# A change to a kernel

A Trainium2 kernel in raw Bass. Each change is traced through the code before it is run; then its result is given, and at the end why.

## The inputs

From the reference program:

~~~python
D_MODEL = 1024
BATCH = 1
SEQ = 512
DEPTH = 1
N_MEM = 256
D_MIX = D_MODEL
D_HYENA = D_MIX // 2
HYENA_GROUPS = 8
HYENA_ORDER = 2
D_MLSTM = D_MIX - D_HYENA
MLSTM_HEADS = 4
MLSTM_HEAD_DIM = D_MLSTM // MLSTM_HEADS
MLSTM_CHUNK = 64
FILTER_BANDS = 16
FILTER_EMB = 1 + 2 * FILTER_BANDS
FILTER_HIDDEN = 64
FILTER_DIRS = 2
FILTER_CH = HYENA_ORDER * FILTER_DIRS * D_HYENA
FILTER_OUT_SCALE = 0.05
DECAY_TARGET = 1e-2
SHORT_DECAY_PCT = 0.3
LONG_DECAY_PCT = 1.5
XATTN_HEADS = 4
XATTN_HEAD_DIM = D_MODEL // XATTN_HEADS
D_FF = 4 * D_MODEL
EPS = 1e-6
HY_COLS = (HYENA_ORDER + 1) * D_HYENA
ML_QK_COLS = 2 * D_MLSTM
ML_GATE_COLS = 4 * MLSTM_HEADS
D_IN_PROJ = HY_COLS + ML_QK_COLS + 2 * D_MLSTM + ML_GATE_COLS
CHUNK = 64
CONV_WIDTH = D_MODEL
CONV_GROUPS = 16
CONV_K = 3
LRU_WIDTH = D_MODEL
LRU_HEADS = 16
LRU_HEAD_DIM = LRU_WIDTH // LRU_HEADS
LRU_CONV_K = 4
LRU_C = 8.0
D_FF_2 = ((-(-8 * D_MODEL // 3)) + 255) // 256 * 256
RMS_EPS = 1e-6
def setup_inputs(seed=0):
    out = dict(first_inputs(seed))
    for name, value in second_inputs(seed + 1).items():
        if name != "x":
            out[name + "_2"] = value
    return out
def setup_inputs(seed=0):
    import zlib
    import numpy as np
    out = dict(_drawn_inputs(seed))
    spreads = {}
    factors = {'hy_filt_freq1': 8.0,
     'hy_filt_freq2': 8.0,
     'hy_norm_g': 4.124,
     'ml_conv_b': 4.245,
     'ml_norm_g': 3.862,
     'norm_x_g': 8.0,
     'norm_mem_g': 8.0,
     'norm_ff_g': 2.793,
     'lru_ba_2': 24.096,
     'lru_bx_2': 8.0,
     'gate_bias_2': 8.0,
     'ln2_g_2': 4.804}
    for name, (base, spread) in spreads.items():
        noise = np.random.default_rng([zlib.crc32(name.encode()), seed]).standard_normal(out[name].shape)
        drawn = base * np.exp(spread * noise) if base else spread * noise
        out[name] = jnp.asarray(drawn.astype(out[name].dtype))
    for name, factor in factors.items():
        out[name] = (out[name] * factor).astype(out[name].dtype)
    return out
~~~

## The kernel

This version passes the check below. Parts that the changes do not touch are left out, as marked.

~~~python
import math
from contextlib import ExitStack
import numpy as np
import concourse.bass as bass
from concourse import mybir
F32 = mybir.dt.float32
F32R = mybir.dt.float32r
ALU = mybir.AluOpType
ACT = mybir.ActivationFunctionType
AX = mybir.AxisListType
P = 128
T = 512
TT = T // P
HALF = T // 2
D = 1024
KT = D // P
MEM = 256
# ... lines 18 to 24 stand in the diff
S_GATE = S_SPEC + N_SPEC
S_QK = S_GATE + N_GATE
S_Z = S_QK + N_QK
S_HY = S_Z + N_Z
S_WOUT = S_HY + 2 * N_HY + N_KV
# ... lines 30 to 32 left out
S_IN = S_FF + N_FF
# ... lines 34 to 40 left out
K_BANKS = (3, 4, 3, 4, 3, 1, 3, 1)
E_GATE = 0
E_QK = E_GATE + N_GATE
E_Z = E_QK + N_QK
E_WOUT = E_Z + N_Z
E_WQ = E_WOUT + N_SQ
E_XO = E_WQ + N_SQ
E_FF = E_XO + N_SQ
E_IN = E_FF + N_FF
E_MG = E_IN
# ... lines 51 to 56 stand in the diff
FFN_CHUNKS = (8, 8, 6)
COLUMNS = (("mix_g", 8), ("tc0", 12), ("tc1", 12), ("tc2", 12), ("tcb", 12), ("qc0", 8), ("qc1", 8), ("qc2", 8),
           ("qcb", 8), ("gate_b", 4), ("x_g", 8), ("mem_g", 8), ("ff_g", 8), ("fin_g", 8), ("ln1_g", 8),
           ("ca0", 8), ("ca1", 8), ("ca2", 8), ("cb0", 8), ("cb1", 8), ("cb2", 8), ("cb3", 8), ("cbb", 8),
           ("ba", 8), ("bx", 8), ("lam", 8), ("gba", 8), ("gbb", 8), ("ln2_g", 8), ("fin2_g", 8),
           ("hy_g", 4), ("ml_g", 4), ("fb1", 1), ("fr1", 1), ("fb2", 1), ("fr2", 1), ("sgn", 1), ("rate", 16), ("gain2", 8))
# ... lines 63 to 67 left out
NCOL = 304
assert _n <= NCOL
KB = 1024
# ... lines 71 to 77 left out
        self.eng, self.sem, self.n, self.off = eng, sem, 0, 0
# ... lines 79 to 85 left out
class _ChainLoop:
    def __init__(self, chain, times, per):
        self.chain, self.times, self.per = chain, times, per
# ... lines 89 to 94 left out
    def __exit__(self, *exc):
# ... lines 96 to 99 left out
        c.n = self.n0 + self.per * self.times
        return self.cm.__exit__(*exc)
def build(nc, A, out):
    ctx = ExitStack()
    with ctx:
        def at(name, cols, offset, dt=F32):
            return nc.alloc_sbuf_tensor_at("m_" + name, [P, cols], dt, offset=SBUF0 + offset)
        def sem(name):
            return ctx.enter_context(nc.semaphore(name))
        raw = at("raw", RING * STRIP, 0)
        w_lo = at("w_lo", RING * STRIP, 0, F32R)
        w_hi = at("w_hi", RING * STRIP, 16 * KB, F32R)
        h = at("h", KT * T, 96 * KB)
        XH = at("XH", KT * T, 64 * KB, F32R)
        XL = at("XL", KT * T, 80 * KB, F32R)
        YH = at("YH", KT * T, 160 * KB + 128, F32R)
        YL = at("YL", KT * T, 176 * KB + 128, F32R)
        YM = at("YM", 4 * T, 32 * KB, F32R)
        x_in = at("x_in", KT * T, 136 * KB + 128)
        sqx = at("sqx", KT * T, 96 * KB)
        taps = [at("taps0", 16 * T // 2, 32 * KB, F32R), at("taps1", 12 * T, 96 * KB, F32R),
                at("taps2", 8 * T, 136 * KB + 128, F32R), at("taps3", 2 * T, 188 * KB + 128, F32R),
# ... lines 122 to 128 stand in the diff
        red = at("red", T, 179 * KB + 128)
        xs = at("xs", 2 * T, 184 * KB + 128)
        Hc = at("Hc", 2 * TT * T, 152 * KB + 128)
        Hs = at("Hs", 2 * TT * T, 168 * KB + 128)
        HB = at("HB", 2 * T, 184 * KB + 128)
        TM = at("TM", 16 * T, 96 * KB)
# ... lines 135 to 157 left out
        NH = at("NH", KT * MEM, 48 * KB, F32R)
        NL = at("NL", KT * MEM, 56 * KB, F32R)
        K = at("K", KT * MEM, 80 * KB)
        V = at("V", 2 * D, 152 * KB + 128)
        OL = at("OL", KT * T, 48 * KB, F32R)
        Q = at("Q", KT * T, 136 * KB)
        PR = at("PR", 2 * TT * MEM, 112 * KB)
        PT = at("PT", 4 * T, 120 * KB)
# ... lines 166 to 184 left out
        small = 192 * KB
        const = at("const", NCOL + 4 * P, small + 256)
        sums = at("sums", 16, small + 256 + (NCOL + 4 * P) * 4)
        ident = const[:, NCOL:NCOL + P]
        ones = const[:, NCOL + P:NCOL + 2 * P]
        tri = [const[:, NCOL + 2 * P:NCOL + 3 * P], const[:, NCOL + 3 * P:NCOL + 4 * P]]
        rstd = at("rstd", T, small + 7712)
# ... lines 192 to 197 stand in the diff
        def dcol(name, k):
            return const[:, bass.ds(k + COL[name], 1)]
        ps = ctx.enter_context(nc.psum_tensor("ps", [P, 8, T], F32))
        def tile(buf, k):
            return buf[:, k * T:(k + 1) * T]
        def tap_pair(half, k):
            n = k * 2 + half
            at0 = (0, 4, 10, 14, 15, 16)
            home = next(i for i in range(5) if n < at0[i + 1])
            return taps[home][:, (n - at0[home]) * 2 * T:(n - at0[home] + 1) * 2 * T]
        def tap(kind, half, k):
            return tap_pair(half, k)[:, kind * T:(kind + 1) * T]
        def dtile(buf, k):
            return buf[:, bass.ds(k * T, T)]
        def f(ap):
            return ap.bitcast(F32)
        landed = [sem(f"landed{i}") for i in range(RING)]
        hi_ready = sem("hi_ready")
        lo_ready = sem("lo_ready")
        pe_done = sem("pe_done")
# ... lines 218 to 229 left out
        achain = sem("achain")
        f_hid = sem("f_hid")
        f_arg = sem("f_arg")
        f_zero = sem("f_zero")
        f_neg = sem("f_neg")
# ... lines 235 to 245 left out
        spec_out = sem("spec_out")
        f_sin = sem("f_sin")
        f_tap = sem("f_tap")
# ... lines 249 to 254 stand in the diff
        norm_two = sem("norm_two")
        norm_rstd = sem("norm_rstd")
        x_ready = sem("x_ready")
# ... lines 258 to 342 left out
        def weights(n, tt=None):
# ... lines 344 to 350 left out
        def _(sp):
# ... lines 352 to 367 left out
            with sp.Fori(0, full) as i:
                for u in range(RING):
                    sp.wait_ge(pe_done, i * RING + u + 1)
# ... lines 371 to 373 left out
            for u in range(rest):
                n = RING + full * RING + u
                sp.wait_ge(pe_done, n - RING + 1)
# ... lines 377 to 382 left out
        def _(pool):
            def low(slot):
                for part in range(2):
                    c = slice(slot * STRIP + part * (STRIP // 2), slot * STRIP + (part + 1) * (STRIP // 2))
                    nc.gpsimd.tensor_tensor(w_lo[:, c], raw[:, c], f(w_hi[:, c]), ALU.subtract).then_inc(lo_ready, 1)
            def lows(first, end):
                full, rest = divmod(end - first, RING)
                if full:
                    with pool.Fori(0, full) as i:
                        for u in range(RING):
                            pool.wait_ge(hi_ready, i * RING + (first + u + 1))
# ... lines 394 to 397 left out
            def product_low(o, j):
                pool.wait_ge(q_hi, o * TT + j + 1)
                b = (j % 2) * 2
                nc.gpsimd.tensor_tensor(QL[:, 2 * j * T:(2 * j + 2) * T], qs[:, b * T:(b + 2) * T],
                                        f(QH[:, 2 * j * T:(2 * j + 2) * T]), ALU.subtract).then_inc(p_ready, 1)
# ... lines 403 to 414 left out
        def _(pe):
            def three(dst, slot, k, xh, xl, first, last):
                c = slice(slot * STRIP + k * P, slot * STRIP + (k + 1) * P)
                pe.matmul(dst, w_hi[:, c], xh, start=first, stop=False)
                pe.matmul(dst, w_hi[:, c], xl, start=False, stop=False)
                return pe.matmul(dst, w_lo[:, c], xh, start=False, stop=last)
            def strip(n, slot, bank, xh, xl, kt=KT, taken=None, needs=None, counts=None, width=T):
                pe.wait_ge(lo_ready, (n + 1) * 2)
                if taken is not None:
                    pe.wait_ge(evac, taken)
                if needs is not None:
                    pe.wait_ge(*needs)
                for k in range(kt):
                    if counts is not None:
                        pe.wait_ge(counts[0], counts[1] + (k + 1))
                    mm = three(ps[:, bank, 0:width], slot, k, xh[:, k * width:(k + 1) * width],
                               xl[:, k * width:(k + 1) * width], k == 0, k == kt - 1)
                mm.then_inc(pe_done, 1)
            def square(s_first, e_first, xh, xl, ready=None, second=None):
                for u in range(N_SQ):
                    strip(s_first + u, (s_first + u) % RING, u % 4, xh, xl, taken=e_first + u - 3,
# ... lines 436 to 438 left out
            def norm(n):
                pe.wait_ge(norm_sum, n)
                pe.matmul(ps[:, 7, :], ones, acc[:], start=True, stop=True).then_inc(norm_all, 1)
            def unit(q):
# ... lines 443 to 448 stand in the diff
                elif q == 2:
# ... lines 450 to 456 stand in the diff
                                   start=True, stop=not at_zero)
                    if at_zero:
                        pe.wait_ge(ld_skip, 16)
                        pe.matmul(ps[:, b, :], ident[0:1, :], skip[0:1, o * T:(o + 1) * T], start=False, stop=True)
                mm.then_inc(f_tap, 1)
            def vo_strip(n, units):
                i, slot = n % 4, n % RING
                pe.wait_ge(lo_ready, (n + 1) * 2)
                if n == 4:
                    pe.wait_ge(f_sd, 2)
                for tt in range(TT):
                    for kk in range(2):
# ... lines 469 to 471 left out
                        a = slice(k * T + tt * P, k * T + (tt + 1) * P)
                        c = slice(slot * STRIP + kk * T, slot * STRIP + (kk + 1) * T)
                        dst = ps[:, n // 4 * 4 + tt, :]
                        pe.matmul(dst, XH[:, a], w_hi[:, c], start=(k == 0), stop=False)
                        pe.matmul(dst, XL[:, a], w_hi[:, c], start=False, stop=False)
                        mm = pe.matmul(dst, XH[:, a], w_lo[:, c], start=False, stop=(k == KT - 1))
                    if tt == TT - 1:
                        mm.then_inc(pe_done, 1)
# ... lines 480 to 482 left out
            pe.matmul(ps[0:64, 4, :], feat[0:33, T:T + 64], feat[0:33, 0:T], start=True, stop=True).then_inc(f_hid, 1)
            vo_strip(0, {})
            pe.wait_ge(f_sin, 1)
            pe.matmul(ps[:, 5, :], feat[0:64, T + 64:T + 192], hid[0:64, :], start=True, stop=True).then_inc(f_hid, 1)
# ... lines 487 to 490 left out
            for tt in range(TT):
                mm = pe.matmul(ps[:, 6, tt:tt + 1], acc[:, tt * P:(tt + 1) * P], ones[:, 0:1], start=True, stop=True)
            mm.then_inc(x_cols, 1)
            vo_strip(3, {1: 0, 3: 1})
            vo_strip(4, {2: 2, 3: 3})
            vo_strip(5, {1: 4, 3: 5})
# ... lines 497 to 520 stand in the diff
                      taken=E_GATE + u - 2 if u >= 3 else None, needs=(spec_out, N_SPEC) if u in (1, 2) else None)
            def transposed(bank, b):
                for tt in range(TT):
                    mm = pe.transpose(ps[:, bank, tt * P:(tt + 1) * P], cbuf[:, b * T + tt * P:b * T + (tt + 1) * P],
                                      ident)
                return mm
            def z_turn(m):
                pe.wait_ge(z_conv, m + 1)
                if m:
                    pe.wait_ge(z_kept, m)
                else:
                    pe.wait_ge(vo_kept, N_VO)
                transposed(4, 0).then_inc(z_turned, 1)
            def blocks(first, end):
                for b in range(first, end):
                    m, k = divmod(b, KT)
                    n = S_Z + m
                    if k == 0:
                        pe.wait_ge(lo_ready, (n + 1) * 2)
# ... lines 540 to 542 left out
                    mm = three(ps[:, 3 - m % 2, :], n % RING, k, tile(XH, k), tile(XL, k), k == 0, k == KT - 1)
                    if k == KT - 1:
                        mm.then_inc(pe_done, 1)
            blocks(0, BLOCKS_FIRST)
            pe.wait_ge(g_rows, 1)
            for q, src in enumerate((gA, gE)):
                if q:
                    pe.wait_ge(g_em, 1)
                for d in range(2):
                    for tt in range(TT):
                        c = q * 32 + (d * TT + tt) * 4
                        mm = pe.transpose(ps[:, 7, c:c + 4], src[0:4, d * T + tt * P:d * T + (tt + 1) * P],
                                          ident[0:4, 0:4])
            mm.then_inc(g_cols, 1)
            pe.wait_ge(qk_free, N_QK + 2)
# ... lines 558 to 564 left out
            def outputs(unit):
# ... lines 566 to 571 left out
                for tt in range(TT):
                    js = range(tt, TT) if d else range(tt + 1)
                    for j in js:
                        v = (hd * TT + j) * (P + 1)
                        mm = pe.matmul(ps[:, 6 + tt // 2, (tt % 2) * 256:(tt % 2) * 256 + P + 1],
                                       weights(unit * TT + j, tt), VX[:, v:v + P + 1],
                                       start=(j == js[0]), stop=(j == js[-1]))
                mm.then_inc(m_out, 1)
# ... lines 580 to 594 left out
            def back(first, count0):
                for q in range(4):
# ... lines 597 to 599 left out
                    for tt in range(TT):
                        c = (first + q) * T + tt * P
                        mm = pe.transpose(ps[:, b, tt * P:(tt + 1) * P], TM[:, c:c + P], ident)
                    mm.then_inc(y_back, 1)
            def keys(i):
                n = K_STRIPS[i]
                pe.wait_ge(lo_ready, (n + 1) * 2)
                if i == 1:
                    pe.wait_ge(z_kept, N_Z)
# ... lines 609 to 612 left out
                for k in range(KT):
                    c = slice(k * MEM, (k + 1) * MEM)
                    mm = three(ps[:, K_BANKS[i], 0:MEM], n % RING, k, NH[:, c], NL[:, c],
                               k == 0, k == KT - 1)
                mm.then_inc(pe_done, 1)
            def values(i):
                n, b = V_STRIPS[i], i // 4 * 2
                pe.wait_ge(lo_ready, (n + 1) * 2)
                if i % 4 == 0:
                    pe.wait_ge(z_used, 14 + i // 4 * 2)
                for mt in range(2):
                    for kk in range(2):
# ... lines 625 to 629 left out
                        mm = pe.matmul(ps[:, b + mt, :], NH[:, a], w_lo[:, c], start=False, stop=(k == KT - 1))
                mm.then_inc(pe_done, 1)
            def forward(o, j):
                n = HY_STRIPS[o][j // 2]
                pe.wait_ge(lo_ready, (n + 1) * 2)
                for part in range(2):
# ... lines 636 to 642 left out
                    half = (part + j // 2) % 2
                    for k in range(2):
                        mm = three(ps[:, b, :], n % RING, (j % 2) * 4 + part * 2 + k,
                                   tile(ZH, k * 2 + half), tile(ZL, k * 2 + half), k == 0, k == 1)
                    mm.then_inc(pe_done if part and j % 2 else freq, 1)
            def inverse(o, j):
                n = HY_STRIPS[o][2 + j // 2]
                pe.wait_ge(lo_ready, (n + 1) * 2)
# ... lines 651 to 660 left out
                for part in range(2):
                    half = (part + j // 2) % 2
                    for k in range(2):
                        mm = three(ps[:, 4 + half * 2 + k, :], n % RING, (j % 2) * 4 + part * 2 + k,
                                   tile(QH, 2 * j + part), tile(QL, 2 * j + part), j == 0, j == 3)
                if j % 2:
                    mm.then_inc(pe_done, 1)
# ... lines 668 to 693 left out
            def wout_part(u, ks):
                for k in ks:
                    mm = three(ps[:, u % 4, :], (S_WOUT + u) % RING, k, tile(XH, k), tile(XL if k >= 4 else YM, k),
                               k == 4, k == 3)
                return mm
            for u in range(4):
                pe.wait_ge(lo_ready, (S_WOUT + u + 1) * 2)
# ... lines 701 to 706 left out
            for k in range(4):
                pe.wait_ge(mixed, 4 + k + 1)
                mm = wout_part(0, (k,))
            mm.then_inc(pe_done, 1)
            for u in range(1, N_SQ):
                if u >= 4:
                    pe.wait_ge(lo_ready, (S_WOUT + u + 1) * 2)
# ... lines 714 to 717 left out
            def scores(hd):
# ... lines 719 to 724 left out
                for tt in range(TT):
                    for dt in range(2):
                        c = 2 * hd + dt
                        mm = pe.matmul(ps[:, (1 - hd % 2) * 6 + tt // 2, (tt % 2) * MEM:(tt % 2 + 1) * MEM],
                                       Q[:, c * T + tt * P:c * T + (tt + 1) * P], K[:, c * MEM:(c + 1) * MEM],
                                       start=(dt == 0), stop=(dt == 1))
                    mm.then_inc(s_done, 1)
            def turned(hd):
# ... lines 733 to 735 left out
                for mt in range(2):
                    for tt in range(TT):
                        c = (hd % 2) * TT * MEM + tt * MEM + mt * P
                        mm = pe.transpose(ps[:, 2 + mt, tt * P:(tt + 1) * P], PR[:, c:c + P], ident)
                mm.then_inc(s_t, 1)
            def attended(hd):
# ... lines 742 to 744 left out
                for dt in range(2):
                    for mt in range(2):
                        c = mt * D + (2 * hd + dt) * P
                        mm = pe.matmul(ps[:, 4 + dt, :], V[:, c:c + P], tile(PT, hd % 2 * 2 + mt),
                                       start=(mt == 0), stop=(mt == 1))
                    mm.then_inc(s_o, 1)
# ... lines 751 to 763 left out
            def ff_up(c, i):
                for u in range(4):
                    first = isinstance(c, int) and i == 0 and u == 0
                    strip(c * 16 + i * 4 + (S_FF + u), (S_FF + u) % RING, u, YH, YL,
                          taken=c * 16 + i * 4 + (E_FF + u - 3), counts=(x_ready, 2 * KT) if first else None)
                    if first:
                        norm(3)
            def ff_down(c):
                with pe.Fori(0, 2) as i:
                    for u in range(4):
                        strip(c * 16 + i * 4 + (S_FF + 8 + u), (S_FF + u) % RING, u, FH, FL,
                              taken=c * 16 + i * 4 + (E_FF + 8 + u - 3), counts=(hidden, c * 8) if u == 0 else None)
# ... lines 776 to 782 left out
            def in_turn(i):
                for v in range(2):
                    mt = i * 2 + v
                    first = isinstance(mt, int) and mt == 0
                    for w in range(5):
                        n = v * 6 + w
                        if first:
                            taken, needs = E_IN + w - 3 if w < 4 else None, None
                        else:
                            taken, needs = None, (in_free[w], mt)
                        strip(i * 12 + (S_IN + n), (S_IN + n) % RING, w, XH, XL, taken=taken, needs=needs,
                              counts=(x_ready, 3 * KT) if first and w == 0 else None)
                        if first and w == 0:
                            norm(4)
                            pe.matmul(ps[:, 6, :], ones, e0[:], start=True, stop=True).then_inc(norm_two, 1)
                    n = v * 6 + 5
                    pe.wait_ge(lo_ready, (i * 12 + (S_IN + n + 1)) * 2)
# ... lines 800 to 802 left out
                    for g in range(2):
                        mm = three(ps[:, 5 + g, :], (S_IN + n) % RING, g, uH[:], uL[:], True, True)
                    mm.then_inc(pe_done, 1)
# ... lines 806 to 810 left out
            with pe.Fori(0, KT) as m:
                for u, (xh, xl) in enumerate(((XH, XL), (AH, AL), (XH, XL), (BH, BL))):
                    strip(m * 4 + (S_MG + u), (S_MG + u) % RING, u, xh, xl, taken=m * 4 + (E_MG + u - 3),
                          needs={1: (a_ready, KT), 3: (b_ready, KT)}.get(u))
# ... lines 815 to 834 left out
        def _(act):
            def high(n, slot, count):
                act.wait_ge(landed[slot], count * 16)
                c = slice(slot * STRIP, (slot + 1) * STRIP)
                act.activation(w_hi[:, c], raw[:, c], ACT.Copy).then_inc(hi_ready, 1)
            def ahead(n):
                m = n + 3
                if m < N_STRIPS:
                    high(m, m % RING, m // RING + 1)
# ... lines 844 to 846 left out
            def root(n, dst=rstd):
                act.wait_ge(norm_inv, n + 1)
                c = slice(0, MEM if n == 0 else T)
                act.activation(dst[:, c], s0[:, c], ACT.Sqrt).then_inc(norm_rstd, 1)
# ... lines 851 to 854 left out
            def tiles_out(r, s, e, gain, dh, first=0, second=None):
                for u in range(KT):
# ... lines 857 to 859 left out
                    if dh is not None:
                        act.activation(tile(dh, u), tile(h, u), ACT.Copy, scale=gain(u)).then_inc(x_high, 1)
# ... lines 862 to 864 left out
                    if second is not None:
                        if u:
                            act.wait_ge(summed_two, u)
                        act.activation(e1[:], tile(h, u), ACT.Square, scale=second(u)).then_inc(squared_two, 1)
            act.dma_start(feat[0:64, :], A["feat"]).then_inc(ld_feat, 16)
# ... lines 870 to 872 left out
            act.dma_start(decay[:], A["decay"]).then_inc(ld_decay, 16)
            def x_highs(i):
                act.wait_ge(ld_x[i], 16)
                for k in (2 * i, 2 * i + 1):
                    act.activation(tile(XH, k), tile(x_in, k), ACT.Copy, scale=col("mix_g", k)).then_inc(f_xh, 1)
            def x_squares(i):
# ... lines 879 to 886 stand in the diff
            x_highs(1)
            high(1, 1, 1)
            x_highs(2)
            x_highs(3)
            act.wait_ge(f_arg, 1)
            act.activation(hid[0:64, :], red[0:64, :], ACT.Sin).then_inc(f_sin, 1)
# ... lines 893 to 897 left out
            ahead(0)
            act.wait_ge(f_arg, 2)
            act.activation(hid[0:64, :], red[0:64, :], ACT.Sin).then_inc(f_sin, 1)
# ... lines 901 to 907 stand in the diff
            ahead(2)
            unit_high(0)
            ahead(3)
            unit_high(1)
            def tokens(dst, at0):
                return dst[:, at0:].rearrange("p (h t c) -> p h t c", h=4, t=TT)
# ... lines 914 to 917 left out
            for tt in range(TT):
                act.activation(tokens(VX, 0)[:, :, tt, 0:P], heads(tt), ACT.Copy, scale=misc[:, 76 + tt:77 + tt]
# ... lines 920 to 931 left out
            for tt in range(TT):
                act.activation(tokens(TM, 12 * T)[:, :, tt, :], heads(4 + tt), ACT.Sigmoid,
                               scale=misc[:, 76 + tt:77 + tt]).then_inc(vo_kept, 1)
# ... lines 935 to 942 stand in the diff
                        ins = act.activation(dst, ps[:, (s % 2) * 4 + part * 2 + o, :], ACT.Copy)
                        if o == 1 and (part == 1 or s == 4):
                            ins.then_inc(spec_out, 1)
                        else:
                            ins.then_inc(achain, 1)
            def memory_highs(first, end):
                for k in range(first, end):
                    c = slice(k * MEM, (k + 1) * MEM)
                    act.wait_ge(mem_n, k + 1)
                    act.activation(NH[:, c], memf[:, c], ACT.Copy).then_inc(mem_high, 1)
# ... lines 953 to 962 left out
            act.activation(misc[:, 8:16], misc[:, 0:8], ACT.Exp, scale=-1.0).then_inc(sp_exp, 1)
# ... lines 964 to 972 left out
            act.activation(gX[0:4, :], gX[0:4, :], ACT.Exp, scale=-1.0).then_inc(g_exp, 1)
# ... lines 974 to 978 left out
            act.activation(gE[0:4, :], gE[0:4, :], ACT.Exp, scale=-1.0).then_inc(g_em, 1)
# ... lines 980 to 982 left out
            def keep(m):
                act.wait_ge(z_turned, m + 1)
                act.activation(tile(TM, m), ps[:, 4, :], ACT.Copy).then_inc(z_kept, 1)
# ... lines 986 to 997 left out
            for n in range(STEPS):
# ... lines 999 to 1004 left out
                act.activation(e, ps[:, 5, causal(n)], ACT.Relu, bias=misc[:, c:c + 1], scale=-1.0).then_inc(m_arg, 1)
                act.wait_ge(m_arg, n + 1)
                act.activation(e, e, ACT.Exp, scale=-1.0).then_inc(m_exp, 1)
# ... lines 1008 to 1014 left out
            def z_highs(o, k):
                act.wait_ge(z_sum, 2 * o + k + 1)
                c = slice(2 * k * T, (2 * k + 2) * T)
                act.activation(ZH[:, c], qs[:, c], ACT.Copy).then_inc(z_high, 1)
# ... lines 1019 to 1041 left out
            def evens(o):
                act.wait_ge(pe_done, HY_STRIPS[o][3] + 1)
                for k in range(2):
                    act.activation(tile(ftmp, k), ps[:, 4 + k, :], ACT.Copy).then_inc(i_even, 1)
# ... lines 1046 to 1104 left out
            for q in range(4):
# ... lines 1106 to 1109 left out
                act.activation(XH[:, q * T + HALF:(q + 1) * T], ps[:, b, T - 1:HALF - 1:-1], ACT.Copy,
                               scale=col("hy_g", q)).then_inc(mix_hi, 1)
# ... lines 1112 to 1126 left out
            for hd in range(4):
# ... lines 1128 to 1131 left out
                act.activation(PT[:, c], ps[:, 2:4, :].rearrange("p a b -> p (a b)"), ACT.Copy).then_inc(s_tcopy, 1)
# ... lines 1133 to 1139 left out
            def lru_turn(mt):
# ... lines 1141 to 1151 left out
                act.activation(uH[:], t2[1][:], ACT.Copy).then_inc(u_high, 1)
                act.wait_ge(a_in, mt + 1)
                act.activation(atap[:], pA[:, 2:T + 2], ACT.Copy, scale=col("ca2", mt)).then_inc(a_tap, 1)
                ahead(n + 3)
                act.wait_ge(a_full, mt + 1)
                act.activation(tile(AH, mt), yA[:], ACT.Copy).then_inc(a_high, 1)
                ahead(n + 4)
                act.wait_ge(pe_done, n + 6)
                act.activation(t2[6][:], ps[:, 5, :], ACT.Sigmoid, bias=col("ba", mt)).then_inc(achain, 1)
                act.activation(t2[7][:], ps[:, 6, :], ACT.Sigmoid, bias=col("bx", mt)).then_inc(gates_free, 1)
                ahead(n + 5)
                act.wait_ge(gates_free, mt + 1)
                act.activation(t2[8][:], t2[6][:], ACT.Exp, scale=col("rate", mt)).then_inc(lru_a, 1)
                act.activation(t2[10][:], t2[6][:], ACT.Tanh, scale=col("rate", 8 + mt)).then_inc(achain, 1)
# ... lines 1166 to 1200 left out
        def _(dve):
            ch = Chain(dve, dchain)
            def split(dh, dl, src, scale, done, n_done=1):
                ch.add(dve.tensor_scalar(dh, src, scale, None, ALU.mult))
                ch.sync()
                dve.scalar_tensor_tensor(dl, src, scale, f(dh), ALU.mult, ALU.subtract).then_inc(done, 1)
            def norm_start(n):
                dve.wait_ge(norm_all, n + 1)
# ... lines 1209 to 1220 left out
            C2 = float(np.float32(np.round((TWO_PI - C1) * 2 ** 22) / 2 ** 22))
            C3 = TWO_PI - C1 - C2
            MAGIC = 1.5 * 2 ** 23
            def argument(n):
                dve.wait_ge(f_hid, n + 1)
                rows_ = slice(0, (64, P)[n])
                a, r = s0[rows_, :], s1[rows_, :]
                ch.sync()
                ch.add(dve.tensor_scalar(a, ps[rows_, 4 + n, :], col(("fb1", "fb2")[n], 0, rows_.stop),
                                         col(("fr1", "fr2")[n], 0, rows_.stop), ALU.add, ALU.mult))
# ... lines 1231 to 1233 left out
                ch.add(dve.tensor_scalar(r, r, MAGIC, None, ALU.subtract))
# ... lines 1235 to 1239 left out
                    dve.wait_ge(f_sin, 1)
                dve.tensor_scalar(red[rows_, :], a, 3.1415925, -3.1415925, ALU.min, ALU.max).then_inc(f_arg, 1)
            def x_low(k):
# ... lines 1243 to 1261 stand in the diff
            x_low(1)
            argument(0)
            for k in range(2, KT):
# ... lines 1265 to 1271 left out
            dve.tensor_tensor(acc[:], sqx[:, 0:T], sqx[:, T:2 * T], ALU.add).then_inc(norm_sum, 1)
            dve.wait_ge(x_cols, 1)
            ch.add(dve.tensor_scalar(misc[:, 68:72], ps[:, 6, 0:TT], 1.0 / D, EPS, ALU.mult, ALU.add))
# ... lines 1275 to 1284 stand in the diff
                              ).then_inc(mem_sum, 1)
            dve.wait_ge(norm_all, 1)
            dve.tensor_scalar(s1[:, 0:MEM], ps[:, 4, 0:MEM], 1.0 / D, EPS, ALU.mult, ALU.add).then_inc(n_read, 1)
            dve.wait_ge(norm_all, 2)
# ... lines 1289 to 1293 left out
            for k in range(KT):
                c = slice(k * MEM, (k + 1) * MEM)
                dve.scalar_tensor_tensor(memf[:, c], memf[:, c], col("mem_g", k), s1[:, MEM:2 * MEM],
                                         ALU.mult, ALU.mult).then_inc(mem_n, 1)
            for k in range(KT):
                c = slice(k * MEM, (k + 1) * MEM)
                dve.wait_ge(mem_high, k + 1)
                dve.tensor_tensor(NL[:, c], memf[:, c], f(NH[:, c]), ALU.subtract).then_inc(mem_ready, 1)
# ... lines 1302 to 1331 left out
            dve.wait_ge(pe_done, S_SPEC + N_SPEC)
# ... lines 1333 to 1388 left out
            def z_convolved(m):
# ... lines 1390 to 1403 left out
                dve.scalar_tensor_tensor(cbuf[:, HALF:T], pbuf[:, T + 1:HALF + 1:-1], col("tc2", m),
                                         cbuf[:, 2 * T - 1:T + HALF - 1:-1], ALU.mult, ALU.add).then_inc(z_conv, 1)
            dve.wait_ge(conv, N_QK)
            dve.wait_ge(qk_free, N_QK + 2)
# ... lines 1408 to 1475 left out
            def z_lows(o, k):
                dve.wait_ge(z_high, 2 * o + k + 1)
                c = slice(2 * k * T, (2 * k + 2) * T)
                dve.tensor_tensor(ZL[:, c], qs[:, c], f(ZH[:, c]), ALU.subtract).then_inc(z_ready, 1)
# ... lines 1480 to 1500 left out
            def mlstm_lows():
                for q in range(4):
                    dve.wait_ge(y_back, q + 1)
                    dve.wait_ge(mix_hi, q + 1)
                    dve.scalar_tensor_tensor(tile(XL, 4 + q), ps[:, 6 + q % 2, :], col("ml_g", q), f(tile(XH, 4 + q)),
                                             ALU.mult, ALU.subtract).then_inc(mixed, 1)
# ... lines 1507 to 1680 left out
            for u in range(KT):
# ... lines 1682 to 1686 left out
                dve.scalar_tensor_tensor(tile(XL, u), tile(h, u), col("gain2", u), f(tile(XH, u)),
                                         ALU.mult, ALU.subtract).then_inc(x_ready, 1)
# ... lines 1689 to 1698 left out
            dve.wait_ge(norm_all, 5)
# ... lines 1700 to 1712 left out
            for mt in range(KT):
# ... lines 1714 to 1728 left out
                dve.tensor_tensor(uL[:], t2[1][:], f(uH[:]), ALU.subtract).then_inc(u_pair, 1)
# ... lines 1730 to 1748 left out
                dve.tensor_tensor(tile(AL, mt), yA[:], f(tile(AH, mt)), ALU.subtract).then_inc(a_ready, 1)
# ... lines 1750 to 1823 left out
            dve.sem_inc(norm_sum, 1)
            norm(6, 7)
            for k in range(KT):
# ... lines 1827 to 1838 stand in the diff
    z_sin[:, 0] = np.where(np.arange(HALF) % 2 == 0, 1.0, -1.0)
    weight = np.full((T, 1), 1.0 / T)
    weight[0] = 0.5 / T
    inverse = (z_cos.T * weight, z_sin.T * weight)
# ... lines 1843 to 1850 stand in the diff
    spec, order = pack(spec), pack(order)
    t = np.linspace(0.0, 1.0, T, dtype=np.float32)[:, None]
    w = np.float32(2 * math.pi / T) * np.arange(T, dtype=np.float32)[:, None]
    bands = np.linspace(1e-4, 15, 16, dtype=np.float32)[None, :]
    arg = (bands * w).astype(np.float32).astype(np.float64)
    feat = np.concatenate([t, np.cos(arg), -np.sin(arg)], axis=1).astype(np.float32)
# ... lines 1857 to 1863 stand in the diff
    x = {k: np.asarray(v) for k, v in inputs.items()}
    x = {k: (v[0] if v.ndim > 1 else v) for k, v in x.items()}
    spec, order, feat, decay = _tables()
    def strips(w, kt=8):
        k, n = w.shape
        s = w.reshape(k // P, P, n // P, P).transpose(2, 1, 0, 3).reshape(n // P, P, k)
        if k < STRIP:
            s = np.concatenate([s, np.zeros((n // P, P, STRIP - k), w.dtype)], axis=2)
        return s
    def pairs(w):
        halves = [w[:, c:c + T] for c in (0, T)]
        return np.stack([np.concatenate([s[2 * i * P:(2 * i + 1) * P], s[(2 * i + 1) * P:(2 * i + 2) * P]], axis=1)
                         for s in halves for i in range(4)])
    w_in = x["w_in"]
    gates = np.zeros((D, P), np.float32)
    for at, g in ((0, 1), (32, 3), (64, 0), (96, 2)):
        gates[:, at:at + 4] = w_in[:, 3584 + 4 * g:3584 + 4 * g + 4]
    keys = strips(x["xa_wk"])
    parts = [pairs(w_in[:, 2560:3584]), spec, strips(gates), strips(w_in[:, 1536:2560]), strips(w_in[:, 0:1536]),
             order[0:1], keys[0:4], order[1:4], keys[4:8], order, pairs(x["xa_wv"]),
# ... lines 1884 to 1894 left out
    parts.append(np.stack([ga, woa, gb, wob], axis=1).reshape(-1, P, STRIP))
    parts.append(strips(x["w_o_2"]))
    gate, up = strips(x["w_ffn_gate_2"]), strips(x["w_ffn_up_2"])
    both = np.stack([gate, up], axis=1)
    at = 0
# ... lines 1900 to 1959 left out
~~~

## The check

Each version is built for the chip and then run in the instruction-level simulator with its race detector on. The run must end, and the outputs must be finite and agree with the reference within bounds. A version can fail by a data race, a semaphore race, a deadlock, NaN or inf, wrong values, a read of memory that it has not written, or a refusal by the build. The simulator fills memory that was never written with NaN and refuses most reads of bytes that still belong to an earlier tile. The race detector takes semaphore waits and drains, with what follows from them, as order. Queue order serves between TensorE's matmuls and transposes, except in the row-tile case below; on another engine it does not order a compute instruction's write after an earlier compute instruction's read, whatever the distance. It also counts as data races, when nothing orders them, two engines on one PSUM bank and 32-partition quadrant, reads included; two matmuls from different row tiles of one tiling mode into one bank and quadrant; and two Pool instructions in which different Q7 cores both read or both write the same 16 partitions, the cores being counted from each operand's start partition. A wait on an engine's compute instruction covers its earlier compute instructions. Most reads of SBUF or PSUM bytes last written under another tensor's name are refused, padding included.

## Change 1, to the kernel above

~~~diff
--- before.py
+++ after.py
@@ -18,7 +18,7 @@
 EPS = 1e-6
 RING = 4
 STRIP = 8 * P
-N_VO, N_SPEC, N_GATE, N_QK, N_Z, N_HY = 8, 5, 1, 8, 12, 4
+N_VO, N_SPEC, N_GATE, N_QK, N_Z, N_HY = 8, 3, 1, 8, 12, 4
 N_KV, N_SQ, N_FF, N_IN, N_MG, N_FFN = 16, 8, 64, 48, 32, 68
 S_VO = 0
 S_SPEC = S_VO + N_VO
@@ -51,6 +51,7 @@
 E_WO2 = E_MG + N_MG
 E_FFN = E_WO2 + N_SQ
 UNITS = 2 * (T // P)
+UNIT_TILE = (0, 2, 1, 3)
 STEPS = 4 * 2 * TT
 BLOCKS = N_Z * KT
 BLOCKS_FIRST = 2 * KT
@@ -122,7 +123,9 @@
                 at("taps4", 2 * T, 192 * KB + 3584, F32R)]
         w3 = at("w3", 2 * T, 152 * KB + 128)
         decay = at("decay", TT * T, 156 * KB + 128)
-        sd = [at(f"sd{i}", 2 * T, (164 + 4 * i) * KB + 128) for i in range(2)]
+        sd_a = at("sd_a", 2 * T, 164 * KB + 128)
+        odds = [at("odd0", 2 * T, 168 * KB + 128), at("odd1", 2 * T, 176 * KB + 128)]
+        evens_ = [at("even0", 2 * T, 180 * KB + 128), at("even1", 2 * T, 184 * KB + 128)]
         hid = at("hid", T, 172 * KB + 128)
         hneg = at("hneg", T, 174 * KB + 128)
         feat = at("feat", T + 192, 176 * KB + 128)
@@ -192,6 +195,7 @@
         s0 = at("s0", T, small + 9760)
         s1 = at("s1", T, small + 11808)
         acc = at("acc", T, small + 13856)
+        coef = at("coef", 2 * P, small + 13856, F32R)
         misc = at("misc", 80, small + 15904)
         def col(name, k=0, rows=P):
             return const[0:rows, COL[name] + k:COL[name] + k + 1]
@@ -249,6 +253,9 @@
         f_sd = sem("f_sd")
         f_hi = sem("f_hi")
         f_pair = sem("f_pair")
+        f_fold = sem("f_fold")
+        coef_in = sem("coef_in")
+        spec_mid = sem("spec_mid")
         norm_sum = sem("norm_sum")
         norm_all = sem("norm_all")
         norm_inv = sem("norm_inv")
@@ -443,6 +450,7 @@
                 b = (4, 6, 0, 2, 0, 2, 0, 2)[q]
                 if q == 0:
                     pe.wait_ge(f_neg, 1)
+                    pe.wait_ge(f_zero, 2)
                     pe.wait_ge(ld_w3, 16)
                 elif q == 1:
                     pe.wait_ge(c_inv, 1)
@@ -450,7 +458,7 @@
                     pe.wait_ge(vo_kept, TT)
                 elif q >= 4:
                     pe.wait_ge(f_sd, q - 1)
-                o, tt = divmod(q, TT)
+                o, tt = q // TT, UNIT_TILE[q % TT]
                 for part, side in enumerate((hid, hneg)):
                     at_zero = part == 0 and tt == 0
                     mm = pe.matmul(ps[:, b + part, :], side[:, tt * P:(tt + 1) * P], w3[:, o * T:(o + 1) * T],
@@ -497,24 +505,34 @@
             vo_strip(6, {1: 6, 3: 7})
             vo_strip(7, {})
             pe.wait_ge(f_pair, UNITS)
-            for s in range(N_SPEC):
-                n = S_SPEC + s
-                pe.wait_ge(lo_ready, (n + 1) * 2)
+            for s in range(5):
+                n, odd = S_SPEC + s // 2, s in (2, 3)
+                if s % 2 == 0:
+                    pe.wait_ge(lo_ready, (n + 1) * 2)
                 if s == 1:
                     pe.wait_ge(n_read, 2)
                 if s >= 2:
                     pe.wait_ge(spec_out, s - 1)
-                for part in range(2 if s < 4 else 1):
+                for part in ((0, 1), (1, 0), (0, 1), (0, 1), (0,))[s]:
+                    edge = part == 0 and s in (1, 2, 3)
+                    if s == 1 and edge:
+                        pe.wait_ge(coef_in, 2)
                     for o in range(2):
-                        for k in range(TT):
-                            mm = three(ps[:, (s % 2) * 4 + part * 2 + o, :], n % RING, part * TT + k,
-                                       tap(part, 0, o * TT + k), tap(part, 1, o * TT + k), k == 0, k == TT - 1)
+                        dst = ps[:, (s % 2) * 4 + part * 2 + o, :]
+                        for k in range(2):
+                            u = 2 * (2 * o + k) + (odd if part == 0 else not odd)
+                            mm = three(dst, n % RING, ((s % 2) * 2 + part) * 2 + k, tap(part, 0, u), tap(part, 1, u),
+                                       k == 0, k == 1 and not edge)
+                        if edge:
+                            c, u = slice((s > 1) * P, ((s > 1) + 1) * P), 4 * o + (s == 1)
+                            for half in range(2):
+                                mm = pe.matmul(dst, coef[0:1, c], tap(0, half, u)[0:1, :], start=False, stop=half == 1)
                     if s == 0 and part == 0:
                         pe.wait_ge(vo_kept, N_VO)
                         pe.wait_ge(mem_sum, 1)
                         pe.matmul(ps[:, 4, 0:MEM], ones, s0[:, 0:MEM], start=True, stop=True).then_inc(norm_all, 1)
                         pe.matmul(ps[:, 5, :], ones, acc[:], start=True, stop=True).then_inc(norm_all, 1)
-                mm.then_inc(pe_done, 1)
+                mm.then_inc(spec_mid if s in (0, 2) else pe_done, 1)
             strip(S_GATE, S_GATE % RING, 2, XH, XL)
             for u in range(N_QK):
                 strip(S_QK + u, (S_QK + u) % RING, (u + 3) % 4, XH, XL,
@@ -879,8 +897,8 @@
                 c = slice(2 * i * T, (2 * i + 2) * T)
                 act.activation(sqx[:, c], x_in[:, c], ACT.Square).then_inc(x_sq, 1)
             def unit_high(q):
-                act.wait_ge(f_sd, q + 1)
-                act.activation(tap_pair(0, q), sd[q % 2][:], ACT.Copy).then_inc(f_hi, 1)
+                act.wait_ge(f_fold, q + 1)
+                act.activation(tap_pair(0, q), (evens_, odds)[q % 2][q // 2 % 2][:], ACT.Copy).then_inc(f_hi, 1)
             act.wait_ge(ld_const, 16)
             x_highs(0)
             high(0, 0, 1)
@@ -901,7 +919,7 @@
             act.activation(hid[64:P, 1:T], red[64:P, 1:T], ACT.Sin).then_inc(f_sin, 1)
             act.wait_ge(f_zero, 1)
             act.wait_ge(f_sin, 3)
-            act.activation(hneg[:], hid[:], ACT.Copy, scale=col("sgn")).then_inc(f_neg, 1)
+            act.activation(hneg[:, 1:T], hid[:, 1:T], ACT.Copy, scale=col("sgn")).then_inc(f_neg, 1)
             ahead(1)
             act.wait_ge(c_inv, 1)
             act.activation(misc[:, 76:80], misc[:, 72:76], ACT.Sqrt).then_inc(c_root, 1)
@@ -935,8 +953,17 @@
             act.wait_ge(ld_mem, 16)
             act.activation(mem_sq[:], memf[:], ACT.Square).then_inc(mem_sqr, 1)
             def spectrum(s):
-                ahead(S_SPEC + s)
-                act.wait_ge(pe_done, S_SPEC + s + 1)
+                if s % 2 == 0:
+                    ahead(S_SPEC + s // 2)
+                if s == 0:
+                    act.wait_ge(norm_all, 2)
+                    for i in range(2):
+                        act.activation(coef[0:1, i * P:(i + 1) * P], ones[0:1, :], ACT.Copy, scale=1.0 - 0.5 * i
+                                       ).then_inc(coef_in, 1)
+                if s in (0, 2):
+                    act.wait_ge(spec_mid, s // 2 + 1)
+                else:
+                    act.wait_ge(pe_done, S_SPEC + (s + 1) // 2 + (s == 4))
                 for part in range(2 if s < 4 else 1):
                     for o in range(2):
                         dst = HB[:, o * T:(o + 1) * T] if s == 4 else tile((Hc, Hs)[part], o * TT + s)
@@ -1243,19 +1270,32 @@
                 dve.wait_ge(f_xh, k + 1)
                 dve.scalar_tensor_tensor(tile(XL, k), tile(x_in, k), col("mix_g", k), f(tile(XH, k)),
                                          ALU.mult, ALU.subtract).then_inc(x_ready, 1)
-            def sum_and_difference(q):
+            def damped(q):
+                pair = q // 2
                 dve.wait_ge(f_tap, q + 1)
-                if q >= 2:
-                    dve.wait_ge(f_pair, q - 1)
+                if q % 2 == 0 and pair:
+                    dve.wait_ge(f_fold, 2 * pair)
+                if q % 2 and pair >= 2:
+                    dve.wait_ge(f_pair, 2 * pair - 2)
                 b = (4, 6, 0, 2, 0, 2, 0, 2)[q]
-                dec = tile(decay, q % TT).rearrange("p (a c) -> p a c", a=1).to_broadcast([P, 2, T])
-                dve.tensor_tensor(sd[q % 2][:].rearrange("p (a c) -> p a c", a=2), ps[:, b:b + 2, :], dec, ALU.mult
+                dst = odds[pair % 2] if q % 2 else sd_a
+                dec = tile(decay, UNIT_TILE[q % TT]).rearrange("p (a c) -> p a c", a=1).to_broadcast([P, 2, T])
+                dve.tensor_tensor(dst[:].rearrange("p (a c) -> p a c", a=2), ps[:, b:b + 2, :], dec, ALU.mult
                                   ).then_inc(f_sd, 1)
-                dve.wait_ge(f_sd, q + 1)
+            def folded(pair):
+                dve.wait_ge(f_sd, 2 * pair + 2)
+                if pair >= 2:
+                    dve.wait_ge(f_pair, 2 * pair - 3)
+                odd = odds[pair % 2]
+                dve.tensor_tensor(evens_[pair % 2][:], sd_a[:], odd[:], ALU.add).then_inc(f_fold, 1)
+                dve.wait_ge(f_fold, 2 * pair + 1)
+                dve.tensor_tensor(odd[:], sd_a[:], odd[:], ALU.subtract).then_inc(f_fold, 1)
             def unit_low(q):
                 dve.wait_ge(f_hi, q + 1)
-                dve.tensor_tensor(tap_pair(1, q), sd[q % 2][:], f(tap_pair(0, q)), ALU.subtract).then_inc(f_pair, 1)
+                dve.tensor_tensor(tap_pair(1, q), (evens_, odds)[q % 2][q // 2 % 2][:], f(tap_pair(0, q)), ALU.subtract
+                                  ).then_inc(f_pair, 1)
             dve.memset(hid[64:P, 0:1], 0.0).then_inc(f_zero, 1)
+            dve.memset(hneg[:, 0:1], 0.0).then_inc(f_zero, 1)
             ch.add(dve.memset(VX[:].rearrange("p (a c) -> p a c", c=P + 1)[:, :, P:P + 1], 1.0))
             dve.wait_ge(ld_const, 16)
             x_low(0)
@@ -1275,10 +1315,14 @@
             ch.sync()
             dve.reciprocal(misc[:, 72:76], misc[:, 68:72]).then_inc(c_inv, 1)
             dve.wait_ge(ld_decay, 16)
-            for q in range(UNITS):
-                sum_and_difference(q)
-                if q:
-                    unit_low(q - 1)
+            for pair in range(UNITS // 2):
+                damped(2 * pair)
+                damped(2 * pair + 1)
+                if pair:
+                    unit_low(2 * pair - 2)
+                    unit_low(2 * pair - 1)
+                folded(pair)
+            unit_low(UNITS - 2)
             unit_low(UNITS - 1)
             dve.wait_ge(mem_sqr, 1)
             dve.tensor_reduce(s0[:, 0:MEM], mem_sq[:].rearrange("p (k m) -> p m k", k=KT), AX.X, ALU.add
@@ -1827,12 +1871,14 @@
                 dve.scalar_tensor_tensor(tile(h, k), tile(h, k), col("fin2_g", k), rstd[:], ALU.mult, ALU.mult
                                          ).then_inc(y_final, 1)
 def _tables():
-    n = np.arange(T)[:, None]
-    k = np.concatenate([np.arange(0, T, 2), np.arange(1, T, 2)])[None, :]
+    n = np.arange(HALF)[:, None]
+    k = np.concatenate([np.arange(0, T, 4), np.arange(2, T, 4), np.arange(1, T, 2)])[None, :]
     ang = 2 * np.pi * ((n * k) % (2 * T)) / (2 * T)
     cos, sin = np.cos(ang), np.sin(ang)
+    cos[0] = np.where(k[0] % 2 == 1, 0.5, np.where(k[0] % 4 == 2, 0.0, 1.0))
+    sin[0] = np.where(k[0] % 2 == 1, 2.0 - k[0] % 4, 0.0)
     cos_nyq = cos.copy()
-    cos_nyq[:, 0] = np.where(np.arange(T) % 2 == 0, 1.0, -1.0)
+    cos_nyq[:, 0] = np.where(np.arange(HALF) % 2 == 0, 1.0, -1.0)
     m = 2 * np.arange(HALF)[:, None] + 1
     ang = 2 * np.pi * ((m * k) % (4 * T)) / (4 * T)
     z_cos, z_sin = np.cos(ang), np.sin(ang)
@@ -1843,8 +1889,8 @@
     def blk(mat, r, c):
         return mat[r * P:(r + 1) * P, c * P:(c + 1) * P]
     zero = np.zeros((P, P))
-    spec = [[blk(cos, k_, s) for k_ in range(TT)] + [blk(sin, k_, s) for k_ in range(TT)] for s in range(TT)]
-    spec.append([blk(cos_nyq, k_, 0) for k_ in range(TT)] + [zero] * TT)
+    spec = [[blk(part, k_, s) for s in pair for part in (cos, sin) for k_ in range(2)] for pair in ((0, 1), (2, 3))]
+    spec.append([blk(cos_nyq, k_, 0) for k_ in range(2)] + [zero] * 6)
     order = [[blk(part, t_, j) for j in pair for part in (z_cos, z_sin) for t_ in range(2)] for pair in ((0, 1), (2, 3))]
     order += [[blk(part, j, t_) for j in pair for part in inverse for t_ in range(2)] for pair in ((0, 1), (2, 3))]
     pack = lambda strips: np.stack([np.concatenate(s, axis=1) for s in strips]).astype(np.float32)
@@ -1857,7 +1903,8 @@
     ends = [math.log(1e-2) / x for x in (1.5, 0.3)]
     deltas = np.linspace(ends[0], ends[1], T, dtype=np.float32)
     decay = np.exp(-(t * np.abs(deltas)[None, :]).astype(np.float64)).astype(np.float32)
-    return spec, order, feat, decay
+    times = np.concatenate([np.arange(HALF + 1), np.arange(T - 1, HALF, -1)])
+    return spec, order, feat[times], decay[times]
 def kernel(**inputs):
     import concourse.bacc as _bacc
     from concourse.bass_utils import run_bass_kernel_spmd as _run
~~~

### Trace

Step 1. Hunks in order.
- `N_SPEC` goes 5 to 3; every later `S_` constant drops by 2.
- `UNIT_TILE` is new.
- `sd` becomes `sd_a` (164K+128), `odds` (168K, 176K) and `evens_` (180K, 184K), 4 KiB each.
- `coef` lies over the first 1 KiB of `acc`.
- Semaphores `f_fold`, `coef_in` and `spec_mid` are new.
- `unit` adds a wait on `f_zero` 2 and a permuted tile.
- The PE spectrum loop runs five passes over three strips, with edge matmuls.
- `unit_high`, the `hneg` columns and `spectrum` change on ACT.
- `damped`, `folded`, the `hneg` memset and the unit loop change on DVE.
- `_tables` is folded in time.

Step 2. Is the fold algebra right? `times` is 0..256, then 511..257, so row i of tiles 0,1 pairs with T-i, and row 0 pairs 0 with 256. For even k, cos takes the sum and sin the difference; odd k swaps them. In code `u = 2 * (2 * o + k) + (odd if part == 0 else not odd)` says the same. Row 0, cos:
- k%4==0: sum times 1.
- k%4==2: table 0, edge adds 1.0 times unit 4o+1 (difference).
- odd k: 0.5 difference plus 0.5 sum (unit 4o).

Row 0, sin, odd k needs only D(256) times ±1. `hneg[:, 0:1]` is memset to 0, so the sum there is D(256), and `2.0 - k[0] % 4` gives 1 or -1. Nyquist uses the sum. The values agree. The inverse and order tables use the same permuted `k`, with evens in the first half.

Step 3. DVE buffers.
- `damped(2)` waits `f_fold` 2, so both readers of `sd_a` are done.
- `damped(5)` writes `odds[0]` after `f_pair` 2, which is unit_low(1).
- `damped(7)` waits `f_pair` 4.
- `folded(2)` writes `evens_[0]` after `f_pair` 1, and `folded(3)` writes `evens_[1]` after `f_pair` 3, which is unit_low(2).
- In `folded`, the in-place subtract waits `f_fold` 2*pair+1.
- ACT reads are covered by `f_hi` inside unit_low.

No gap appears here.

Step 4. New overlaps. `odds[1]` covers `feat` (176K to 178.75K) and part of `red`; `evens_[0]` covers the rest of `red`. `damped(3)` follows `f_tap` 4, which is after PE's `feat` matmuls and, through `f_neg`, after the last Sin. `evens_[1]` lies where `xs` and `HB` lie. `HB` is written only after `f_pair` 8 through PE. The uses of `xs` and the address of `skip` are in left-out lines.

Step 5. Can ACT, DVE and PE block each other? unit_high(0) now needs units 0 and 1, both in `vo_strip(3, {1: 0, 3: 1})`, whose high half came from `ahead(0)`. unit(7) needs `f_sd` 6, hence damped(5), hence `f_pair` 2, hence unit_high(0) and (1). Strips 5 and 6 come from `ahead(2)` and `ahead(3)`, both already issued around those calls. No cycle shows in the printed order.

Step 6. `coef`: ACT writes after `norm_all` 2, so PE has read `acc`. PE waits `coef_in` 2 before the first edge at s=1. Both operands are F32R, K is 1 on row tile 0, and the flags are `start=False` with stop on the second half. The next DVE write of `acc` is in left-out lines.

Step 7. Strip counts. `S_SPEC`=8 and `S_GATE`=11. PE: s=0 incs `spec_mid` to 1, s=1 `pe_done` to 9, s=2 `spec_mid` to 2, s=3 `pe_done` to 10, s=4 `pe_done` to 11. ACT waits: 1, 9, 2, 8+2=10, 8+2+1=11. These match. ACT `ahead` at s=0, 2, 4 makes strips 11, 12, 13 high, needing `pe_done` 8, 9, 10. There is no hang.

Step 8. PSUM in the spectrum. s=0, 2 use banks 0-3, s=1, 3 use 4-7, and s=4 uses banks 0 and 1. `spec_out` is incremented once per s, reaching 5 after s=4. PE waits `s - 1`, so s=2 needs 1, s=3 needs 2 and s=4 needs 3. The norm results in banks 4,5 are protected by `n_read` 2 at s=1.

Step 9. Who next writes banks 0 and 1? The gate strip takes bank 2 and QK u=0 takes bank 3. QK u=1 takes `(1+3)%4` = 0 and u=2 takes bank 1. Their guard is the unchanged line `needs=(spec_out, N_SPEC) if u in (1, 2) else None`. It used to ask for 5, meaning ACT had finished the s=4 copies out of banks 0,1. With `N_SPEC`=3 it asks for 3, which PE already met before issuing s=4. So the guard no longer covers `spectrum(4)`'s `act.activation(dst, ps[:, 0 + o, :], ...)`.

Step 10. Does another wait order it? `taken` is None for u<3. For u=1, n = S_QK+1 = 13 and `lo_ready` 28 is needed. Strip 13 is made high by `ahead(10)` at the top of `spectrum(4)`, before `act.wait_ge(pe_done, 11)` and before the copies. Its landing needs only `pe_done` 10. Nothing in that chain follows the bank 0 copy. The gate strip (11) and u=0 (strip 12) come from still earlier ACT work. So PE's `start=True` matmul into bank 0 and ACT's read of bank 0 for `HB` are unordered. The Trainium skill's PSUM page says a TensorE write and a ScalarE read on one bank and quadrant collide and return wrong data. For u=2, strip 14 would need ACT's next `ahead`, whose place is left out; u=1 suffices.

Step 11. Ranking. The missing order for QK u=1 exists on every schedule, because the weakened wait is always already met. The fold arithmetic, the new buffers and the strip counts hold in the printed lines. The unseen `skip`, `xs` and `acc` lines are lesser risks. The forecast is a PSUM data race on bank 0 between the second QK strip and the Nyquist copy.

Verdict before the run: it fails with a data race (chance of passing: 4 in 100).

### Result

The version failed with a data race.

~~~text
PsumBankConflict: PSUM bank conflict (core 0): PE WRITE(ps) and the earlier Activation READ(ps) both use PSUM bank 0, partitions 0-31, and nothing orders them: the earlier instruction is Activation instruction #83 and engine PE is only synchronized with Activation instructions through #82.
Prior Instruction I-5610 : ACT Activation wait:S[pe_done]>=11 out=[dt.float32@m_HB_79_set:[[1024, 128], [1, 512]]] in=[dt.float32@ps_set:[[4096, 128], [1, 512]], 0, 1, 0] func=ActivationFunctionType.Copy  update:S[achain]++1
Current Instruction I-786 :  PE Matmult wait:S[spec_out]>=3 out=[dt.float32@ps_set:[[4096, 128], [1, 512]]] in=[dt.float32r@m_XH_53_set:[[4096, 128], [1, 512]], dt.float32r@m_w_hi_51_set+1024:[[4096, 128], [1, 128]]] start_tensor_calc=True stop_tensor_calc=False tile_size=(128, 128) tile_position=(0, 0) 
~~~

## Trying a fix

Steps 9 and 10 found this fault: the guard `needs=(spec_out, N_SPEC)` is the message's `wait:S[spec_out]>=3`, before Matmult I-786 into bank 0. Activation I-5610, behind `pe_done` 11, copies that bank to `m_HB`. The guard must ask for five copy passes.

~~~diff
--- before.py
+++ after.py
@@ -537,5 +537,5 @@
             for u in range(N_QK):
                 strip(S_QK + u, (S_QK + u) % RING, (u + 3) % 4, XH, XL,
-                      taken=E_GATE + u - 2 if u >= 3 else None, needs=(spec_out, N_SPEC) if u in (1, 2) else None)
+                      taken=E_GATE + u - 2 if u >= 3 else None, needs=(spec_out, 5) if u in (1, 2) else None)
             def transposed(bank, b):
                 for tt in range(TT):
~~~

`spec_out` reaches 5 only with the last copy of `spectrum(4)`, so both QK strips follow the reads of banks 0 and 1. The copies wait for `pe_done` 11, already issued, so no cycle arises. `S_SPEC + N_SPEC` on DVE is still the right strip count. The remaining risk is a fault hidden behind this one: a left-out wait that counts `spec_out`, or left-out users of `acc`, `xs` or `skip`. It weighs less than the closed race. Chance of passing: 84 in 100.

The patched version passed the check.

The run confirms that a wait for `spec_out` 5 removes the reported conflict and that no other fault shows in the check; it was not run on a chip. The patch cures the fault and keeps the change whole. It gives up one overlap, as the kernel before the change did: strip `u` = 1 fills bank 0 but also waits for the copy out of bank 1. The DVE's `S_SPEC + N_SPEC` counts strips and needs no mending.

## Why change 1 failed

The deciding rule, in the message and in the Trainium skill's page on PSUM, is that two engines on one bank and quadrant must be ordered. Before the change the guard asked for 5, which only the last copy of the last round reaches; a wait on that copy covers the earlier one too.

On a chip an overlap raises an error and mostly returns wrong data to the reader. Two strips of matmuls lie between, so whether they would overlap in a given run is not known; no wait prevents it.

The trace in hindsight. The forecast was right. Step 9 decided it, by reading the unchanged guard with the new value of `N_SPEC`; step 10 excluded `lo_ready` 28 as a substitute order. Both hold.

Steps 4 and 6 left `xs`, `skip` and the next write of `acc` open because their lines are left out, and step 5 rested partly on the printed order. The patched version, which differs from the failing one in one line, passed. That settles those points for the simulator, along with the fold arithmetic in step 2 and the strip counts in step 7.

To carry over. When a change packs more rounds into fewer weight strips, look up every use of the strip-count constant, unchanged lines included, and check whether a wait uses it to count rounds on a semaphore that still rises once per round.
